# A change to a kernel

A Trainium2 kernel in Tile. Each change is traced through the code before it is run; then its result is given, and at the end why.

## The inputs

From the reference program:

~~~python
D_MODEL = 1024
BATCH = 1
SEQ = 256
DEPTH = 2
N_MIXERS = 4
EPS = 1e-6
F32 = jnp.float32
OUT_SCALE = 0.5
A_HEADS = 4
A_DQK = 128
A_DV = 256
A_CHUNK = 64
A_IN = 2 * A_HEADS * A_DQK + 2 * A_HEADS * A_DV + 2 * A_HEADS
B_HEADS = 8
B_DH = 128
B_BLOCK = 256
B_TOPK = 3
B_QBLOCK = 128
ROPE_THETA = 500000.0
ROPE_DIMS = B_DH // 4
B_IN = 3 * B_HEADS * B_DH
C_HEADS = 4
C_DK = D_MODEL // C_HEADS
C_DV = 2 * C_DK
C_CHUNK = 128
C_ROPE_THETA = 10000.0
C_IN = 2 * C_HEADS * C_DK + 2 * C_HEADS * C_DV
D_RNN = D_MODEL
D_BLOCKS = 4
D_BW = D_RNN // D_BLOCKS
D_CONV = 4
LRU_C = 8.0
D_FF = ((8 * D_MODEL // 3 + 255) // 256) * 256
N_LAYERS_A = len(range(0, DEPTH, N_MIXERS))
N_LAYERS_B = len(range(1, DEPTH, N_MIXERS))
N_LAYERS_C = len(range(2, DEPTH, N_MIXERS))
N_LAYERS_D = len(range(3, DEPTH, N_MIXERS))
kernel_name = 'interleaved_mlstm_moba_retention_rglru_trunk'
~~~

The reference program's inputs, by name, type and shape:

~~~text
x: float32 [1, 256, 1024]
positions: int32 [1, 256]
norm_mix: float32 [2, 1024]
norm_ffn: float32 [2, 1024]
ffn_w_in: float32 [2, 1024, 5632]
ffn_w_out: float32 [2, 2816, 1024]
a_w_in: float32 [1, 1024, 3080]
a_b_gates: float32 [1, 8]
a_g_out: float32 [1, 4, 256]
a_w_out: float32 [1, 1024, 1024]
b_w_in: float32 [1, 1024, 3072]
b_g_q: float32 [1, 128]
b_g_k: float32 [1, 128]
b_w_out: float32 [1, 1024, 1024]
c_w_in: float32 [0, 1024, 6144]
c_g_out: float32 [0, 4, 512]
c_w_out: float32 [0, 2048, 1024]
d_w_in: float32 [0, 1024, 2048]
d_conv_w: float32 [0, 4, 1024]
d_conv_b: float32 [0, 1024]
d_w_gates: float32 [0, 4, 256, 512]
d_b_gates: float32 [0, 4, 512]
d_lru: float32 [0, 1024]
d_w_out: float32 [0, 1024, 1024]
~~~

## The kernel

This version passes the check below. Parts that the changes do not touch are left out, as marked.

~~~python
import heapq
import math
from contextlib import ExitStack
import numpy as np
import concourse.bass as bass
import concourse.tile as tile
from concourse import mybir
from concourse._compat import with_exitstack
F32 = mybir.dt.float32
F16 = mybir.dt.float16
BF16 = mybir.dt.bfloat16
I32 = mybir.dt.int32
AF = mybir.ActivationFunctionType
ALU = mybir.AluOpType
AX = mybir.AxisListType
PSUM = bass.MemoryType.PSUM
P = 128
D = 1024
KD = D // P
S = 256
NT = S // P
EPS = 1e-6
BIG = -1.0e30
WS = 2048.0
AS = 16.0
HS = 1.0 / 4.0
PS = AS * WS
A_H, A_DK, A_DV = 4, 128, 256
A_SQ, A_SV = A_H * A_DK, A_H * A_DV
B_H, B_DH = 8, 128
ROPE_HALF = 16
ROPE_THETA = 500000.0
D_FF = 2816
NFF = D_FF // P
PSC = 1024.0
PA = 16.0
KS = 16.0
A_SCALE = PA * A_DK ** -0.5 / (AS * AS)
DL = {
    "norm": 0.24, "warm": 10, "warm2": 1, "cs": 5.1, "cm": 5.47,
    "mc": 43.69, "args": 13.6, "argn": 1.86, "head1": 2.09, "head0": 10, "headn": 1.87, "atta": 4.34, "zg": 7.18,
}
RAWBUFS, WBUFS = 5, 8
START = [
    ("square", 0), ("rms", 0), ("flip", 0, 0), ("flip", 0, 1), ("square", 1), ("gain",), ("rms", 1), ("uh", 0, 0),
    ("wl", 0), ("ul", 0, 0), ("v", 0, 0), ("flip", 1, 0), ("flip", 1, 1), ("wh", 3), ("wh", 1), ("wh", 2),
    ("wl", 1), ("uh", 1, 0), ("wl", 2), ("ul", 1, 0), ("v", 0, 1), ("v", 0, 2), ("wh", 6), ("v", 1, 0), ("wl", 3),
# ... lines 48 to 51 left out
class Pace:
    def __init__(self):
        self.now, self.jobs, self.n, self.busy, self.hook = 0.0, [], 0, False, None
        self.free = dict(ACT=0.0, DVE=0.0, POOL=0.0, DMA=0.0)
        self.input = self.end = 0.0
        self.chains, self.waiting = [], []
    def work(self, engine, us, lag=0.1):
        self.free[engine] = max(self.now, self.free[engine], self.input) + us
        self.end = self.free[engine] + lag
        if self.input:
            self.input = self.end
    def due(self, engine, us):
        return any(c.todo[0][0] == engine and c.ready < self.now + us for c in self.chains if c.todo)
    def when(self, test, fn):
        job = [0.0, 0, fn]
        self.waiting.append((test, job))
        return job
    def later(self, us, fn):
        job = [self.now + us, self.n, fn]
        self.n += 1
        heapq.heappush(self.jobs, job)
        return job
    def finish(self, job):
        if job[2] is not None:
            fn, job[2] = job[2], None
            busy, self.busy = self.busy, True
            fn()
            self.busy = busy
    def spend(self, us):
        self.now += us
        if self.busy:
            return
        if self.hook is not None:
            self.hook()
        for test, job in list(self.waiting):
            if job[2] is None or test():
                self.waiting.remove((test, job))
                self.finish(job)
        while self.jobs and self.jobs[0][0] <= self.now:
            self.finish(heapq.heappop(self.jobs))
class Chain:
    def __init__(self, pace, todo, lands=False):
        self.pace, self.todo, self.lands, self.ready = pace, list(todo), lands, pace.end
        pace.chains.append(self)
        self.arm()
    def arm(self):
        self.job = self.pace.later(self.ready - 0.3 - self.pace.now, self.step)
    def step(self):
        pace = self.pace
        fn = self.todo.pop(0)[1]
        pace.input = max(self.ready, pace.now)
        fn()
        self.ready, pace.input = pace.end, 0.0
        if self.todo:
            self.arm()
        else:
            pace.chains.remove(self)
    def finish(self):
        while self.todo:
            self.pace.finish(self.job)
    def through(self):
        return not self.todo and self.pace.now >= self.ready
class Engine:
    COST = dict(ACT=(0.14, 1270.0), DVE=(0.1, 960.0), POOL=(0.15, 440.0))
    def __init__(self, engine, name, pace):
        self.engine, self.name, self.pace = engine, name, pace
# ... lines 118 to 121 left out
        def run(*args, **kw):
            n = max(math.prod(x.shape[1:]) for x in list(args) + list(kw.values()) if hasattr(x, "shape"))
            a, b = self.COST[self.name]
            us = a + n / b + (0.1 if kw.get("accum_out") is not None else 0.0)
            if kw.get("op") == ALU.pow:
                us = 1.04
            self.pace.work(self.name, us)
            return fn(*args, **kw)
        return run
class Counted:
    def __init__(self, nc, pace):
        self.nc, self.vector, self.scalar, self.gpsimd = (
            nc, Engine(nc.vector, "DVE", pace), Engine(nc.scalar, "ACT", pace), Engine(nc.gpsimd, "POOL", pace))
    def __getattr__(self, name):
        return getattr(self.nc, name)
def in_queue_order(tc):
    last = {}
    for i in list(tc.nc.cur_bb.bb.instructions):
        if i.engine in last:
            tc.add_manual_dep(i, last[i.engine].name,
                              mybir.DependencyInfo(mybir.DependencyClass.NoSync, mybir.DependencyReason.DATA),
                              reason="queue order")
        last[i.engine] = i
@with_exitstack
def trunk(ctx: ExitStack, tc: tile.TileContext, a: dict, out: bass.AP):
    pace = Pace()
    nc = Counted(tc.nc, pace)
    const = ctx.enter_context(tc.tile_pool(name="const", bufs=1))
    wpool = ctx.enter_context(tc.tile_pool(name="wpool", bufs=1))
    act = ctx.enter_context(tc.tile_pool(name="act", bufs=2))
    small = ctx.enter_context(tc.tile_pool(name="small", bufs=4))
    px = ctx.enter_context(tc.tile_pool(name="px", bufs=4, space=PSUM))
    py = ctx.enter_context(tc.tile_pool(name="py", bufs=4, space=PSUM))
    def xbank(name):
        return px.tile([P, 512], F32, tag="x", name=name)
    def ybank(name):
        return py.tile([P, 512], F32, tag="y", name=name)
    def mm(dst, lhsT, rhs, start, stop):
        nc.tensor.matmul(dst, lhsT, rhs, start=start, stop=stop)
    wa, wb = a["a_w_in"][0], a["b_w_in"][0]
    VCOL, OCOL, GCOL = 2 * A_SQ, 2 * A_SQ + A_SV, 2 * A_SQ + 2 * A_SV
    SB = B_H * B_DH
    def k4(raw):
        return raw.rearrange("p (k n) -> p k n", k=4)
    def in_rows(w, col, half):
        rows = w[half * 512:(half + 1) * 512, col:col + 512].rearrange("(k p) n -> p k n", p=P)
        return lambda raw: [(k4(raw)[:, k, :], rows[:, k, :]) for k in range(4)]
    def ffn_rows(w, f, half):
        src = [w[half * 512:(half + 1) * 512, g * D_FF + f * 256:g * D_FF + (f + 1) * 256].rearrange("(k p) n -> p k n", p=P)
               for g in range(2)]
        return lambda raw: [(k4(raw)[:, 2 * k:2 * k + 2, g * 256:(g + 1) * 256], src[g][:, 2 * k:2 * k + 2, :])
                            for k in range(2) for g in range(2)]
    def out_rows(w, i):
        rows = w[i * 256:(i + 1) * 256, :].rearrange("(k p) n -> p k n", p=P)
        return lambda raw: [(raw[:, (2 * k + n) * 512:(2 * k + n + 1) * 512], rows[:, k, n * 512:(n + 1) * 512])
                            for k in range(2) for n in range(2)]
    specs = []
    for w, cols in ((wa, (VCOL, 0, A_SQ, VCOL + 512, OCOL, OCOL + 512)), (wb, [g * SB + i * 512 for i, g in
                    ((0, 0), (0, 1), (1, 0), (1, 1), (0, 2), (1, 2))])):
        l = 0 if w is wa else 1
        specs += [in_rows(w, c, half) for c in cols for half in range(2)]
        specs += [out_rows((a["a_w_out"], a["b_w_out"])[l][0], i) for i in range(KD // 2)]
        specs += [ffn_rows(a["ffn_w_in"][l], f, half) for f in range(NFF // 2) for half in range(2)]
        specs += [out_rows(a["ffn_w_out"][l], i) for i in range(NFF // 2)]
    class Weights:
        def __init__(self):
            self.raws, self.parts = [], []
            self.highs = self.lows = self.taken = self.freed = 0
            self.hold, self.owed, self.landed, self.split = False, 0, {}, {}
            self.quarters = []
        def load(self, whole=True):
            i = len(self.raws)
            raw = wpool.tile([P, 2048], F32, tag="raw", bufs=RAWBUFS, name=f"raw{i}")
            self.raws.append(raw)
            self.quarters += [(i, view, src) for view, src in specs[i](raw)]
            while whole and self.quarters:
                self.quarter()
        def quarter(self):
            i, view, src = self.quarters.pop(0)
            nc.sync.dma_start(view, src)
            pace.work("DMA", 0.73)
            self.landed[i] = pace.end + 2.2
        def half(self, n):
            return slice(n % 2 * 1024, (n % 2 + 1) * 1024)
        def high(self):
            i, sl = self.highs // 2, self.half(self.highs)
            if i == len(self.parts):
                self.parts.append([wpool.tile([P, 2048], F16, tag=f"w{x}", bufs=WBUFS, name=f"w{x}{i}") for x in "hl"])
            nc.scalar.activation(self.parts[i][0][:, sl], self.raws[i][:, sl], AF.Copy, scale=WS)
            self.split[self.highs] = pace.end
            self.highs += 1
        def low(self):
            i, sl = self.lows // 2, self.half(self.lows)
            h, l = self.parts[i]
            nc.vector.scalar_tensor_tensor(l[:, sl], self.raws[i][:, sl], WS, h[:, sl], op0=ALU.mult, op1=ALU.subtract)
            self.lows += 1
            self.owed += 1 - self.lows % 2
        def load_owed(self, whole=False):
            if self.owed and len(self.raws) < len(specs):
                self.load(whole)
                self.owed -= 1
        def loaded(self, i):
            return i < len(self.raws) and not any(q[0] <= i for q in self.quarters) and self.landed.get(i, 0.0) < pace.now + 0.3
        def ahead(self):
            for _ in range(2):
                if not self.quarters:
                    self.load_owed()
                if self.quarters and pace.free["DMA"] < pace.now + 0.5:
                    self.quarter()
            if self.hold:
                return
            lead = self.lows // 2 - self.taken
            near, room = (0.7, 0.35) if lead < 3 else (1.6, 0.2) if lead < 5 else (3.0, 0.0)
            if self.lows < self.highs and pace.free["DVE"] <= pace.now + room and self.split[self.lows] < pace.now + 0.3 \
                    and (lead < 2 or not pace.due("DVE", near)):
                self.low()
            if self.highs < 2 * (self.freed + WBUFS) and pace.free["ACT"] <= pace.now + room \
                    and self.loaded(self.highs // 2) and (lead < 2 or not pace.due("ACT", near)):
                self.high()
        def take(self, n):
            while self.lows < 2 * (self.taken + n):
                if len(self.raws) < self.lows // 2 + 2:
                    self.load_owed(True)
                while self.quarters and self.quarters[0][0] <= self.lows // 2:
                    self.quarter()
                if self.lows == self.highs:
                    self.high()
                self.low()
            res = self.parts[self.taken:self.taken + n]
            self.taken += n
            return res
        def take_k(self, n, k):
            ps = [(h.rearrange("p (k n) -> p k n", k=k), l.rearrange("p (k n) -> p k n", k=k)) for h, l in self.take(n)]
            return [(h[:, j, :], l[:, j, :]) for h, l in ps for j in range(k)]
        def free(self, n):
            self.freed += n
    ws = Weights()
    ident = const.tile([P, P], F32, name="ident")
# ... lines 260 to 262 left out
    rows_mix = const.tile([KD, P], F32, name="rows_mix")
    zero16 = act.tile([P, 1024], F16, tag="n16", bufs=2, name="zero16")[:, 0:512]
    nc.vector.memset(zero16, 0.0)
    zerob = const.tile([P, P], BF16, name="zerob")
    nc.gpsimd.memset(zerob, 0.0)
    mhalf = const.tile([P, 8], F32, name="mhalf")
    nc.vector.memset(mhalf, -0.5)
    hres = [const.tile([P, D], F32, name=f"x{t}") for t in range(NT)]
# ... lines 271 to 274 left out
    for half in range(2):
        raw = wpool.tile([P, 2048], F32, tag="raw", bufs=RAWBUFS, name=f"raw{half}")
# ... lines 277 to 282 left out
    for _ in range(RAWBUFS - 2):
        ws.load()
    warm = ybank("warm")
    for _ in range(DL['warm']):
        mm(warm, zero16[:, 0:P], zero16, True, True)
    def gain_cols(name, rows, n):
        b = ybank(name)
        nc.tensor.transpose(b[:, 0:n], rows[0:n, :], ident[0:n, 0:n])
        cols = const.tile([P, n], F32, name=f"cols_{name}")
        return b, cols
    def bcast_row(dst, src, n):
        nc.gpsimd.dma_start(dst, bass.AP(tensor=src.tensor, offset=src.offset, ap=[[0, P], [1, n]]))
    def new_u(name):
        both = act.tile([P, KD, 2, S], F16, tag="u16", bufs=1, name=f"u16_{name}")
        return both[:, :, 0, :], both[:, :, 1, :], both
    def square_half(t, n, ss):
        junk = act.tile([P, 512], F32, tag="junk", bufs=1, name="junk")
        nc.scalar.activation(junk, hres[t][:, n * 512:(n + 1) * 512], AF.Square, accum_out=ss[:, n:n + 1])
    def residual_half(t, n, bank, scale, ss=None):
        sl = slice(n * 512, (n + 1) * 512)
        nc.vector.scalar_tensor_tensor(hres[t][:, sl], bank, scale, hres[t][:, sl], op0=ALU.mult, op1=ALU.add)
        if ss is not None:
            square_half(t, n, ss)
    def new_ss(t):
        return small.tile([P, 2], F32, name="ss")
    def rms_factor(ss):
        s1 = small.tile([P, 1], F32, name="s1")
        nc.vector.tensor_scalar(s1, ss[:, 0:1], ss[:, 1:2], D * EPS, op0=ALU.add, op1=ALU.add)
        r = small.tile([P, 1], F32, name="r")
        nc.gpsimd.tensor_tensor(r, s1, mhalf[:, 0:1], op=ALU.pow)
        return r
    def rms(name, t, ss, engine):
        r = rms_factor(ss)
        un = act.tile([P, D], F32, tag="u", name=f"u_{name}")
        for j in range(2):
            sl = slice(j * 512, (j + 1) * 512)
            engine.tensor_scalar(un[:, sl], hres[t][:, sl], r, 1.0, op0=ALU.mult, op1=ALU.mult)
        return un
    def gain_row(src):
        grow = act.tile([P, D], F32, tag="grow", bufs=1, name="grow")
        bcast_row(grow, src, D)
        return grow
    def norm(name, t, ss, grow, u):
        r = rms_factor(ss)
        un = act.tile([P, D], F32, tag="u", name=f"u_{name}{t}")
        c = math.sqrt(D) * AS
        def rest():
            for j in range(2):
                sl = slice(j * 512, (j + 1) * 512)
                v = un[:, sl].rearrange("p (k n) -> p k n", k=4)
                n16 = new16()
                h, l = (n16.rearrange("p (k x s) -> p k x s", k=4, x=2)[:, :, x, :] for x in range(2))
                nc.scalar.activation(h, v, AF.Copy, scale=c)
                nc.vector.scalar_tensor_tensor(l, v, c, h, op0=ALU.mult, op1=ALU.subtract)
                flip16(u[2][:, 4 * j:4 * j + 4, :, t * P:(t + 1) * P].rearrange("p k x s -> p (k x) s"),
                       n16)
        for j in range(2):
            sl = slice(j * 512, (j + 1) * 512)
            nc.vector.scalar_tensor_tensor(un[:, sl], hres[t][:, sl], r, grow[:, sl], op0=ALU.mult, op1=ALU.mult)
        return pace.later(DL['norm'], rest)
    def transpose4(pt, src):
        for i in range(4):
            nc.tensor.transpose(pt[:, i * P:(i + 1) * P], src[:, i * P:(i + 1) * P], ident)
        pace.spend(0.44)
    def split_cols(dh, dl, pt, gcols, k0, t, part):
        sl = slice(t * P, (t + 1) * P)
        for i in range(4):
            src, g, h = pt[:, i * P:(i + 1) * P], gcols[:, k0 + i:k0 + i + 1], dh[:, k0 + i, sl]
            if part == "uh":
                nc.scalar.activation(h, src, AF.Copy, scale=g)
            else:
                nc.vector.scalar_tensor_tensor(dl[:, k0 + i, sl], src, g, h, op0=ALU.mult, op1=ALU.subtract)
    def flip16(dst, src):
        nc.sync.dma_start(dst, src, transpose=True)
        pace.work("DMA", 1.9, 1.3)
    def new16():
        return act.tile([P, 1024], F16, tag="n16", bufs=2, name="n16")
    def parts16(dst, src, engine):
        nc.scalar.activation(dst[:, 0, :], src, AF.Copy)
        engine.tensor_tensor(dst[:, 1, :], src, dst[:, 0, :], op=ALU.subtract)
    def two_parts(dst, src, scale):
        nc.scalar.activation(dst[0], src, AF.Copy, scale=scale)
        nc.vector.scalar_tensor_tensor(dst[1], src, scale, dst[0], op0=ALU.mult, op1=ALU.subtract)
    def proj_tok(dst, u, w, t, ks=range(KD)):
        uh, ul, _ = u
        sl = slice(t * P, (t + 1) * P)
        n = dst.shape[-1]
        for k in ks:
            wh, wl = w[k]
            mm(dst, uh[:, k, sl], wh, k == 0, False)
            mm(dst, uh[:, k, sl], wl, False, False)
            mm(dst, ul[:, k, sl], wh, False, k == KD - 1)
            pace.spend(3 * (n / 2400 + 0.0025))
    def acc_chunk(banks, yh, yl, w, t, first, last, ns=(0, 1)):
        wh, wl = w
        sl = slice(t * P, (t + 1) * P)
        for lhs, rhs, s0, s1 in ((yh, wh, first, False), (yh, wl, False, False), (yl, wh, False, last)):
            for n in ns:
                mm(banks[n], lhs[:, sl], rhs[:, n * 512:(n + 1) * 512], s0, s1)
        pace.spend(0.647 * len(ns))
    u = new_u("a")
    for half in range(2):
        h = wpool.tile([P, 2048], F16, tag="wh", bufs=WBUFS, name=f"wh{half}")
        l = wpool.tile([P, 2048], F16, tag="wl", bufs=WBUFS, name=f"wl{half}")
        ws.parts.append((h, l))
    ws.highs = ws.lows = 4
    w = ws.take_k(2, 4)
    bv0 = [xbank(f"av0{t}") for t in range(NT)]
    def split_chunk(k, op):
        raw = k4(ws.raws[k // 4])[:, k % 4, :]
        if op == "wh":
            nc.scalar.activation(w[k][0], raw, AF.Copy, scale=WS)
        else:
            nc.vector.scalar_tensor_tensor(w[k][1], raw, WS, w[k][0], op0=ALU.mult, op1=ALU.subtract)
    ss = [new_ss(t) for t in range(NT)]
# ... lines 398 to 401 left out
    for _ in range(DL['warm2']):
        mm(warm, zero16[:, 0:P], zero16, True, True)
    un, pts = {}, {}
# ... lines 405 to 429 left out
    pool_a = tc.tile_pool(name="pa", bufs=1)
    pa = pool_a.__enter__()
    gr = pa.tile([P, KD, 8], F32, name="gr")
    nc.gpsimd.dma_start(gr, wa[:, GCOL:].rearrange("(k p) n -> p k n", p=P))
    bgate = pa.tile([P, 8], F32, name="bgate")
    bcast_row(bgate, a["a_b_gates"][0], 8)
    triu = pa.tile([P, P], F32, name="triu")
    ones = pa.tile([P, P], F32, name="ones")
# ... lines 438 to 440 left out
    gout = pa.tile([P, A_SV], F32, name="gout")
    bcast_row(gout, a["a_g_out"][0], A_SV)
    neg_st = pa.tile([P, P], BF16, name="neg_st")
    nc.gpsimd.affine_select(out=neg_st, in_=zerob, pattern=[[1, P]], compare_op=ALU.is_ge, fill=BIG,
                            base=0, channel_multiplier=-1)
    neg_ts = const.tile([P, P], BF16, name="neg_ts")
    nc.gpsimd.affine_select(out=neg_ts, in_=zerob, pattern=[[-1, P]], compare_op=ALU.is_ge, fill=BIG,
                            base=0, channel_multiplier=1)
    identb = const.tile([P, P], BF16, name="identb")
    nc.gpsimd.tensor_copy(identb, ident)
    sel = pa.tile([96, A_H, P], BF16, name="sel")
    m3 = pa.tile([96, S], BF16, name="m3")
# ... lines 453 to 457 left out
    zrow = pa.tile([A_H, S], F32, name="zrow")
    nc.gpsimd.memset(zrow, 0.0)
    va = [pa.tile([P, NT, A_SV], F16, name=f"va{x}") for x in "hl"]
    ones16 = pa.tile([P, 1], F16, name="ones16")
    nc.gpsimd.memset(ones16, 1.0 / PA)
    posi = const.tile([P, NT], I32, name="posi")
    nc.gpsimd.dma_start(posi, a["positions"].rearrange("b (t p) -> p (b t)", p=P))
    gqk = const.tile([P, 2, B_DH], F32, name="gqk")
    bcast_row(gqk[:, 0, :], a["b_g_q"][0], B_DH)
    bcast_row(gqk[:, 1, :], a["b_g_k"][0], B_DH)
    def v_evac(i, t, b):
        two_parts([x[:, t, i * 512:(i + 1) * 512] for x in va], b, 1.0 / WS)
    for t in range(NT):
        v_evac(0, t, bv0[t])
    gh = pa.tile([P, KD, 8], F16, name="gh")
    gl = pa.tile([P, KD, 8], F16, name="gl")
    gate = pa.tile([P, NT, 8], F32, name="gate")
    def g4(name):
        return pa.tile([P, NT, A_H], F32, name=name)
# ... lines 477 to 494 left out
    def cumsum(lf):
        pf = ybank("pf")
        mm(pf[:, 0:A_H], triu, lf[:, 0, :], True, True)
        mm(pf[:, A_H:2 * A_H], ones, lf[:, 0, :], True, False)
        mm(pf[:, A_H:2 * A_H], triu, lf[:, 1, :], False, True)
        nc.vector.tensor_copy(fcum, pf[:, 0:2 * A_H].rearrange("p (t h) -> p t h", t=NT))
        nc.vector.tensor_tensor(acol, gi, fcum, op=ALU.subtract)
    mrow = []
    def cummax():
# ... lines 504 to 506 left out
        m, r1 = (pa.tile([A_H, S], F32, name=n) for n in ("mrow", "mrest"))
        part = pa.tile([A_H, S], BF16, name="part")
# ... lines 509 to 515 left out
    def maxcol():
        pm = ybank("pm")
        for t in range(NT):
            nc.tensor.transpose(pm[:, t * A_H:(t + 1) * A_H], mrow[0][:, t * P:(t + 1) * P], ident[0:A_H, 0:A_H])
        nc.vector.tensor_tensor(mcol, fcum, pm[:, 0:2 * A_H].rearrange("p (t h) -> p t h", t=NT), op=ALU.add)
        nc.scalar.activation(em, mcol, AF.Exp, scale=-1.0)
    wt = pa.tile([P, A_H, 384], F32, name="wt")
    def decay(h):
        b = ybank(f"arg{h}")
        mm(b[:, 0:256], sel[:, h, :], m3, True, False)
        mm(b[:, 0:128], identb, neg_st, False, True)
        mm(b[:, 256:384], sel[:, h, :], m3[:, P:], True, False)
        mm(b[:, 256:384], identb, neg_st, False, True)
        nc.scalar.activation(wt[:, h, 0:256], b[:, 0:256], AF.Exp, bias=acol[:, 0, h:h + 1])
        nc.scalar.activation(wt[:, h, 256:384], b[:, 256:384], AF.Exp, bias=acol[:, 1, h:h + 1])
        pace.spend(0.3)
    aT = [pa.tile([P, 2 * A_H, S], F16, name=f"{n}T") for n in "qk"]
    def qk_done(g, t, b):
        n16 = new16()
        two_parts([n16[:, x * 512:(x + 1) * 512] for x in range(2)], b, 1.0 / WS)
        flip16(aT[g][:, :, t * P:(t + 1) * P], n16)
# ... lines 537 to 552 left out
    zg = pa.tile([P, NT, A_SV], F32, name="zg")
    def scores(h):
        for job in (cs, cm, mc, args[h]):
# ... lines 556 to 562 left out
        pt = pa.tile([P, 384], F32, tag="pt", bufs=2, name="pt")
        nc.vector.scalar_tensor_tensor(pt, b[:, 0:384], A_SCALE, wt[:, h, :], op0=ALU.mult, op1=ALU.mult)
        p16 = pa.tile([P, 2, 384], F16, tag="p16", bufs=2, name="p16")
        parts16(p16, pt, nc.vector)
        return p16
    def attend_a(h, pt):
        nb = ybank(f"num{h}")
        den = xbank(f"den{h}")
        sl = slice(h * A_DV, (h + 1) * A_DV)
# ... lines 572 to 584 left out
        ssq = small.tile([P, NT], F32, name="ssq")
        for t in range(NT):
            junk = act.tile([P, 512], F32, tag="junk", bufs=1, name="junk")
            nc.scalar.activation(junk[:, :A_DV], nb[:, t * A_DV:(t + 1) * A_DV], AF.Square, accum_out=ssq[:, t:t + 1])
        dm = small.tile([P, NT], F32, name="dm")
        nc.vector.scalar_tensor_tensor(dm, den[:, 0:NT], -1.0, em[:, :, h], op0=ALU.mult, op1=ALU.max)
        nc.vector.tensor_tensor(dm, den[:, 0:NT], dm, op=ALU.max)
        rd = small.tile([P, NT], F32, name="rd")
        nc.vector.reciprocal(rd, dm)
        q1 = small.tile([P, NT], F32, name="q1")
# ... lines 595 to 598 left out
        cc = small.tile([P, NT], F32, name="cc")
        nc.gpsimd.tensor_tensor(cc, q1, rd, op=ALU.mult)
        def scale():
            for t in range(NT):
                sl = slice(h * A_DV, (h + 1) * A_DV)
                nc.vector.scalar_tensor_tensor(zg[:, t, sl], nb[:, t * A_DV:(t + 1) * A_DV], cc[:, t:t + 1], gout[:, sl],
                                               op0=ALU.mult, op1=ALU.mult)
        zjobs[h] = pace.later(DL['zg'], scale)
    ajobs, zjobs, sjobs = {}, {}, {}
    def head(h):
        pt = scores(h)
        ajobs[h] = pace.later(DL['atta'], lambda: attend_a(h, pt))
    for i in range(2):
        if i == 1:
            w = ws.take_k(2, 4)
            for t in range(NT):
                b = xbank(f"av1{t}")
# ... lines 616 to 618 left out
        for h in (2 * i, 2 * i + 1):
            sjobs[h] = pace.later(DL[f'head{i}'] + DL['headn'] * (h % 2), lambda h=h: head(h))
    yT = pa.tile([P, 2, KD, S], F16, name="yT")
    yjobs = {}
    def y_part(i, t, b):
        sg = pa.tile([P, 512], F32, tag="sg", bufs=2, name=f"sg{i}{t}")
        nc.scalar.activation(sg, b, AF.Sigmoid, scale=1.0 / PS)
        def gated():
            for h in (2 * i, 2 * i + 1):
                for jobs in (sjobs, ajobs, zjobs):
                    pace.finish(jobs[h])
            nc.vector.scalar_tensor_tensor(sg, sg, math.sqrt(A_DV) * AS, zg[:, t, i * 512:(i + 1) * 512],
                                           op0=ALU.mult, op1=ALU.mult)
        y16 = new16().rearrange("p (x n) -> p x n", x=2)
        def low():
            nc.vector.tensor_tensor(y16[:, 1, :], sg, y16[:, 0, :], op=ALU.subtract)
            flip16(yT[:, i, :, t * P:(t + 1) * P], y16.rearrange("p x n -> p (x n)"))
        yjobs[i, t] = Chain(pace, [("DVE", gated), ("ACT", lambda: nc.scalar.activation(y16[:, 0, :], sg, AF.Copy)), ("DVE", low)], True)
    for i in range(2):
        w = ws.take_k(2, 4)
        for t in range(NT):
            b = xbank(f"ao{i}{t}")
            proj_tok(b, u, w, t)
            y_part(i, t, b)
        ws.free(2)
    def out_proj(name, y, ready, u_next, grow):
        w = []
        banks = [[xbank(f"{name}o{t}{n}") for n in range(2)] for t in range(NT)]
        def part(t, ks, ns=(0, 1)):
            for k in ks:
                if len(w) <= k:
                    w.extend(ws.take_k(1, 2))
                ready(t, k)
                acc_chunk(banks[t], *y(k), w[k], t, k == 0, k == KD - 1, ns)
        half = KD // 2
        part(0, range(half))
        part(1, range(half), (0,))
        part(0, range(half, KD))
        ss = new_ss(0)
        for n in range(2):
            residual_half(0, n, banks[0][n], 1.0 / PS, ss)
        j0 = norm(name, 0, ss, grow, u_next)
        ss = new_ss(1)
        for n in range(2):
            part(1, range(half if n == 0 else 0, KD), (n,))
            ws.hold = True
            residual_half(1, n, banks[1][n], 1.0 / PS, ss)
        pace.finish(j0)
        ws.free(4)
        return norm(name, 1, ss, grow, u_next)
    def ready_a(t, k):
        yjobs[k // 4, t].finish()
    grow = gain_row(a["norm_ffn"][0])
    u = new_u("f0")
    j1 = out_proj("a", lambda k: (yT[:, k // 4, k % 4], yT[:, k // 4, 4 + k % 4]), ready_a, u, grow)
    pool_a.__exit__(None, None, None)
    def ffn(l, u, j1, u_next, grow, middle):
        pool_f = tc.tile_pool(name=f"pf{l}", bufs=1)
        pfp = pool_f.__enter__()
        hT = pfp.tile([P, NFF // 2, 4, S], F16, name=f"h{l}")
        def hid(k):
            return hT[:, k // 2, k % 2], hT[:, k // 2, 2 + k % 2]
        def hidden(f, t, w):
            b = (xbank, ybank)[t](f"gu{l}{f}{t}")
            proj_tok(b, u, w, t)
            sg = pfp.tile([P, 256], F32, tag="fsg", bufs=2, name=f"fsg{l}{f}{t}")
            nc.scalar.activation(sg, b[:, 0:256], AF.Silu, scale=1.0 / PS)
            hf = pfp.tile([P, 256], F32, tag="fh", bufs=4, name=f"fh{l}{f}{t}")
            h16 = new16()[:, 0:512]
            h2 = h16.rearrange("p (x n) -> p x n", x=2)
            def prod():
                nc.vector.scalar_tensor_tensor(hf, b[:, 256:512], HS / PS, sg, op0=ALU.mult, op1=ALU.mult)
            def low():
                nc.vector.tensor_tensor(h2[:, 1, :], hf, h2[:, 0, :], op=ALU.subtract)
                flip16(hT[:, f, :, t * P:(t + 1) * P], h16)
            hjobs[f, t] = Chain(pace, [("DVE", prod), ("ACT", lambda: nc.scalar.activation(h2[:, 0, :], hf, AF.Copy)), ("DVE", low)])
        hjobs = {}
        w = [ws.take_k(2, 4) for _ in range(2)]
        for t in range(NT):
            if t == 1:
                pace.finish(j1)
                ws.hold = False
            for f in range(2):
                hidden(f, t, w[f])
                if t == 1:
                    ws.free(2)
        for f in range(2, NFF // 2):
            w = ws.take_k(2, 4)
            for t in range(NT):
                hidden(f, t, w)
            ws.free(2)
            if f == 2 and middle is not None:
                middle()
        banks = [[xbank(f"f{l}o{t}{n}") for n in range(2)] for t in range(NT)]
        npc, tail = NFF // 2, 4
        for i in range(npc - tail):
            w = ws.take_k(1, 2)
            for j in range(2):
                k = 2 * i + j
                for t in range(NT):
                    hjobs[k // 2, t].finish()
                    acc_chunk(banks[t], *hid(k), w[j], t, k == 0, False)
            ws.free(1)
        w = ws.take_k(tail, 2)
        k0 = NFF - 2 * tail
        scale = 1.0 / (WS * HS)
        orow = out.rearrange("b s d -> (b s) d")
        job = None
        for t in range(NT):
            last_layer = u_next is None
            ss = None if last_layer else new_ss(t)
            for ns in ((0, 1),) if t == 0 else ((0,), (1,)):
                for j in range(2 * tail):
                    k = k0 + j
                    hjobs[k // 2, t].finish()
                    acc_chunk(banks[t], *hid(k), w[j], t, False, k == NFF - 1, ns)
                if t == 1:
                    ws.hold = True
                for n in ns:
                    residual_half(t, n, banks[t][n], scale, ss)
                    if last_layer:
                        sl = slice(n * 512, (n + 1) * 512)
                        nc.sync.dma_start(orow[t * P:(t + 1) * P, sl], hres[t][:, sl])
            if not last_layer:
                if job is not None:
                    pace.finish(job)
                job = norm(f"f{l}", t, ss, grow, u_next)
        ws.free(tail)
        pool_f.__exit__(None, None, None)
        return job
    ng = 2
    pos = const.tile([P, NT], F32, name="pos")
    inv = const.tile([P, ROPE_HALF], F32, name="inv")
    gq = const.tile([P, B_DH], F32, name="gq")
    tab = const.tile([P, ng, NT, 4, ROPE_HALF], F32, name="tab")
    def rope_tables():
# ... lines 755 to 759 left out
        ang = small.tile(shp, F32, name="ang")
# ... lines 761 to 766 left out
        for off, shift in ((0.0, 0.0), (0.25, math.pi / 2)):
            kk = small.tile(shp, F32, name=f"kk{len(res)}")
# ... lines 769 to 771 left out
            rr = small.tile(shp, F32, name=f"rr{len(res)}")
# ... lines 773 to 778 left out
            sn = small.tile(shp, F32, name=f"sn{len(res)}")
            nc.scalar.activation(sn, rr, AF.Sin)
            res.append(sn)
        sin, cos = res
        for g in range(ng):
# ... lines 784 to 791 left out
        nc.gpsimd.memset(gq[:, 0:2 * ROPE_HALF], sc)
        nc.gpsimd.tensor_tensor(gq[:, 2 * ROPE_HALF:], gqk[:, 0, 2 * ROPE_HALF:], gqk[:, 1, 2 * ROPE_HALF:], op=ALU.mult)
        nc.gpsimd.tensor_scalar(gq[:, 2 * ROPE_HALF:], gq[:, 2 * ROPE_HALF:], sc, 1.0, op0=ALU.mult, op1=ALU.mult)
    def middle():
        pace.later(1.0, rope_tables)
    u_next = new_u("b")
    j1 = ffn(0, u, j1, u_next, gain_row(a["norm_mix"][1]), middle)
    u = u_next
    pool_b = tc.tile_pool(name="pb", bufs=1)
    pb = pool_b.__enter__()
    qkT = [pb.tile([P, 2, 8, S], F16, name=f"b{n}T") for n in "qk"]
    vb = [pb.tile([P, NT, D], F16, name=f"vb{x}") for x in "hl"]
    tjobs = {}
    def qk_norm(g, i, t, b):
        sq = act.tile([P, 512], F32, tag="junk", bufs=1, name="sq")
        ss = small.tile([P, 4], F32, name="ss4")
        for h in range(4):
            sl = slice(h * B_DH, (h + 1) * B_DH)
            nc.scalar.activation(sq[:, sl], b[:, sl], AF.Square, accum_out=ss[:, h:h + 1])
        c = 1.0 if g == 0 else KS ** -2
        pace.input = pace.end
        nc.gpsimd.tensor_scalar(ss, ss, B_DH * EPS * PS * PS, c, op0=ALU.add, op1=ALU.mult)
        rs = small.tile([P, 4], F32, name="rs4")
        nc.gpsimd.tensor_tensor(rs, ss, mhalf[:, 0:4], op=ALU.pow)
        pace.input = 0.0
        qn = pb.tile([P, 4, B_DH], F32, tag="qn", bufs=3, name="qn")
        src = qn.rearrange("p h d -> p (h d)")
        n16 = new16().rearrange("p (x n) -> p x n", x=2)
        def scale():
            for h in range(4):
                bh = b[:, h * B_DH:(h + 1) * B_DH]
                if g == 0:
                    nc.vector.scalar_tensor_tensor(qn[:, h, :], bh, rs[:, h:h + 1], gq, op0=ALU.mult, op1=ALU.mult)
                else:
                    nc.scalar.activation(qn[:, h, :], bh, AF.Copy, scale=rs[:, h:h + 1])
        def rotate():
            H = ROPE_HALF
            t1 = pb.tile([P, 4, 2, 2 * H], F32, tag="t1", bufs=2, name="t1")
            shp = [P, 4, 2, 2 * H]
            nc.vector.tensor_tensor(t1, qn[:, :, 0:2 * H].unsqueeze(2).to_broadcast(shp),
                                    tab[:, g, t].rearrange("p (a b) n -> p a (b n)", a=2).unsqueeze(1).to_broadcast(shp),
                                    op=ALU.mult)
            for o in range(2):
                nc.vector.tensor_tensor(qn[:, :, o * H:(o + 1) * H], t1[:, :, 0, o * H:(o + 1) * H],
                                        t1[:, :, 1, (1 - o) * H:(2 - o) * H], op=ALU.add)
        def high():
            nc.scalar.activation(n16[:, 0, :], src, AF.Copy)
        def low():
            nc.vector.tensor_tensor(n16[:, 1, :], src, n16[:, 0, :], op=ALU.subtract)
            flip16(qkT[g][:, i, :, t * P:(t + 1) * P], n16.rearrange("p x n -> p (x n)"))
        tjobs[g, i, t] = Chain(pace, [("DVE" if g == 0 else "ACT", scale), ("DVE", rotate), ("ACT", high), ("DVE", low)], True)
    vjobs, last = {}, [0.0]
    def parts_chain(dst, src, scale):
        nc.scalar.activation(dst[0], src, AF.Copy, scale=scale)
        return Chain(pace, [("DVE", lambda: nc.vector.scalar_tensor_tensor(dst[1], src, scale, dst[0],
                                                                           op0=ALU.mult, op1=ALU.subtract))])
    def v_done(i, t, b):
        vjobs[i, t] = parts_chain([x[:, t, i * 512:(i + 1) * 512] for x in vb], b, 1.0 / WS)
    pts = {}
    def softmax(h):
        for t in range(NT):
            for g in range(2):
                tjobs[g, h // 4, t].finish()
        b = ybank(f"s{h}")
        (qh, ql), (kh, kl) = [(x[:, h // 4, h % 4], x[:, h // 4, 4 + h % 4]) for x in qkT]
        for t in range(NT):
            dst = b[:, t * P:t * P + (t + 1) * P]
            sl, ks = slice(t * P, (t + 1) * P), slice(0, (t + 1) * P)
            mm(dst, qh[:, sl], kh[:, ks], True, False)
            mm(dst, qh[:, sl], kl[:, ks], False, False)
            mm(dst, ql[:, sl], kh[:, ks], False, False)
            mm(b[:, 2 * t * P:(2 * t + 1) * P], identb, neg_ts, False, True)
        pace.spend(0.6)
        mx = small.tile([P, NT], F32, name="mx")
        p = pb.tile([P, 384], F32, tag="p", bufs=4, name="p")
        sm = small.tile([P, NT], F32, name="sm")
        rs = small.tile([P, NT], F32, name="rsm")
        p16 = pb.tile([P, 2, 384], F16, tag="p16", bufs=3, name="p16")
        cols = (slice(0, 128), slice(128, 384))
        def biggest():
            for t in range(NT):
                nc.vector.tensor_reduce(mx[:, t:t + 1], b[:, cols[t]], axis=AX.X, op=ALU.max, negate=True)
        def exps():
            for t in range(NT):
                nc.scalar.activation(p[:, cols[t]], b[:, cols[t]], AF.Exp, bias=mx[:, t:t + 1], accum_out=sm[:, t:t + 1])
        def factor():
            nc.vector.tensor_scalar(sm, sm, 1.0 / PSC, None, op0=ALU.mult)
            nc.vector.reciprocal(rs, sm)
        def high():
            for t in range(NT):
                nc.scalar.activation(p16[:, 0, cols[t]], p[:, cols[t]], AF.Copy, scale=rs[:, t:t + 1])
        def low():
            for t in range(NT):
                nc.vector.scalar_tensor_tensor(p16[:, 1, cols[t]], p[:, cols[t]], rs[:, t:t + 1], p16[:, 0, cols[t]],
                                               op0=ALU.mult, op1=ALU.subtract)
            pT = pb.tile([P, 2, 3, P], F16, tag="pT", bufs=6, name=f"pT{h}")
            flip16(pT.rearrange("p x c s -> p (x c) s"), p16.rearrange("p x n -> p (x n)"))
            pts[h] = [pT[:, x].rearrange("p c s -> p (c s)") for x in range(2)]
        last[0] = pace.now
        pace.end = pace.now + 0.15
        fjobs[h] = Chain(pace, [("DVE", biggest), ("ACT", exps), ("DVE", factor), ("ACT", high), ("DVE", low)], True)
    fjobs = {}
    oh = pb.tile([P, KD, S], F16, name="oh")
    ol = pb.tile([P, KD, S], F16, name="ol")
    def attend_b(hp):
        b = ybank(f"o{hp}")
        for j in range(2):
# ... lines 899 to 905 left out
            for st, mv, n in ((0, 0, 0), (0, 1, 1), (1, 0, 2)):
                mm(b[:, c + P:c + S], vb[st][:, 1, sl], pts[h][mv][:, 256:384], False, n == 2)
        pace.spend(1.0)
        parts[hp] = parts_chain([x[:, 2 * hp:2 * hp + 2, :] for x in (oh, ol)], b.rearrange("p (h s) -> p h s", h=2), 1.0 / PSC)
    sjobs, ojobs, parts = {}, {}, {}
    def scores_when(h):
        chains = [tjobs[g, h // 4, t] for g in range(2) for t in range(NT)]
        return lambda: all(c.through() for c in chains) and pace.now >= last[0] + 1.7
    def outputs_when(hp):
        def test():
            return all(2 * hp + j in fjobs and fjobs[2 * hp + j].through() for j in range(2)) \
                and all((hp // 2, t) in vjobs and vjobs[hp // 2, t].through() for t in range(NT))
        return test
    for i in range(2):
        ww = {}
        order = [(0, 0), (1, 0), (0, 1), (1, 1)] if i == 0 else [(0, 0), (0, 1), (1, 0), (1, 1)]
        for g, t in order:
            if g not in ww:
                ww[g] = ws.take_k(2, 4)
            if i == 0 and t == 1 and g == 0:
                pace.finish(j1)
                ws.hold = False
            b = xbank(f"b{g}{i}{t}")
            proj_tok(b, u, ww[g], t)
            qk_norm(g, i, t, b)
            if t == 1:
                ws.free(2)
        for h in range(4 * i, 4 * i + 4):
            sjobs[h] = pace.when(scores_when(h), lambda h=h: softmax(h))
    for i in range(2):
        w = ws.take_k(2, 4)
        for t in range(NT):
            b = xbank(f"bv{i}{t}")
# ... lines 939 to 941 left out
        for hp in (2 * i, 2 * i + 1):
            ojobs[hp] = pace.when(outputs_when(hp), lambda hp=hp: attend_b(hp))
    def ready_b(t, k):
        pace.finish(ojobs[k // 2])
        parts[k // 2].finish()
    grow = gain_row(a["norm_ffn"][1])
    u = new_u("f1")
    j1 = out_proj("b", lambda k: (oh[:, k, :], ol[:, k, :]), ready_b, u, grow)
# ... lines 950 to 952 left out
_INS = ["x", "positions", "norm_mix", "norm_ffn", "ffn_w_in", "ffn_w_out", "a_w_in", "a_b_gates", "a_g_out",
        "a_w_out", "b_w_in", "b_g_q", "b_g_k", "b_w_out"]
def kernel(**inputs):
# ... lines 956 to 959 left out
    for name in _INS:
        x = np.ascontiguousarray(inputs[name])
        arrays[f"in_{name}"] = x
        args[name] = nc.dram_tensor(f"in_{name}", x.shape, mybir.dt.from_np(x.dtype), kind="ExternalInput").ap()
    out = nc.dram_tensor("out_0", (1, S, D), F32, kind="ExternalOutput").ap()
# ... lines 965 to 969 left out
~~~

## The check

Each version is built for the chip and then run in the instruction-level simulator with its race detector on. The run must end, and the outputs must be finite and agree with the reference within bounds. A version can fail by a data race, a semaphore race, a deadlock, NaN or inf, wrong values, a read of memory that it has not written, or a refusal by the build. The simulator fills memory that was never written with NaN and refuses most reads of bytes that still belong to an earlier tile. Tile gives a tile its slot at its first write; tiles of one tag take their slots in the order in which the code first writes them, while other ready work may be reordered; a deadlock over slots is found when the kernel is built. The race detector takes semaphore waits and drains, with what follows from them, as order. Queue order serves between TensorE's matmuls and transposes, except in the row-tile case below; on another engine it does not order a compute instruction's write after an earlier compute instruction's read, whatever the distance. It also counts as data races, when nothing orders them, two engines on one PSUM bank and 32-partition quadrant, reads included; two matmuls from different row tiles of one tiling mode into one bank and quadrant; and two Pool instructions in which different Q7 cores both read or both write the same 16 partitions, the cores being counted from each operand's start partition. A wait on an engine's compute instruction covers its earlier compute instructions. Most reads of SBUF or PSUM bytes last written under another tensor's name are refused, padding included.

## Change 1, to the kernel above

~~~diff
--- before.py
+++ after.py
@@ -37,7 +37,7 @@
 KS = 16.0
 A_SCALE = PA * A_DK ** -0.5 / (AS * AS)
 DL = {
-    "norm": 0.24, "warm": 10, "warm2": 1, "cs": 5.1, "cm": 5.47,
+    "warm": 10, "warm2": 1, "cs": 5.1, "cm": 5.47,
     "mc": 43.69, "args": 13.6, "argn": 1.86, "head1": 2.09, "head0": 10, "headn": 1.87, "atta": 4.34, "zg": 7.18,
 }
 RAWBUFS, WBUFS = 5, 8
@@ -187,7 +187,7 @@
         def __init__(self):
             self.raws, self.parts = [], []
             self.highs = self.lows = self.taken = self.freed = 0
-            self.hold, self.owed, self.landed, self.split = False, 0, {}, {}
+            self.owed, self.landed, self.split = 0, {}, {}
             self.quarters = []
         def load(self, whole=True):
             i = len(self.raws)
@@ -228,10 +228,8 @@
                     self.load_owed()
                 if self.quarters and pace.free["DMA"] < pace.now + 0.5:
                     self.quarter()
-            if self.hold:
-                return
             lead = self.lows // 2 - self.taken
-            near, room = (0.7, 0.35) if lead < 3 else (1.6, 0.2) if lead < 5 else (3.0, 0.0)
+            near, room = (0.7, 0.35) if lead < 4 else (1.6, 0.2) if lead < 6 else (3.0, 0.0)
             if self.lows < self.highs and pace.free["DVE"] <= pace.now + room and self.split[self.lows] < pace.now + 0.3 \
                     and (lead < 2 or not pace.due("DVE", near)):
                 self.low()
@@ -309,7 +307,9 @@
         s1 = small.tile([P, 1], F32, name="s1")
         nc.vector.tensor_scalar(s1, ss[:, 0:1], ss[:, 1:2], D * EPS, op0=ALU.add, op1=ALU.add)
         r = small.tile([P, 1], F32, name="r")
+        pace.input = pace.end
         nc.gpsimd.tensor_tensor(r, s1, mhalf[:, 0:1], op=ALU.pow)
+        pace.input = 0.0
         return r
     def rms(name, t, ss, engine):
         r = rms_factor(ss)
@@ -323,23 +323,36 @@
         bcast_row(grow, src, D)
         return grow
     def norm(name, t, ss, grow, u):
-        r = rms_factor(ss)
         un = act.tile([P, D], F32, tag="u", name=f"u_{name}{t}")
         c = math.sqrt(D) * AS
-        def rest():
-            for j in range(2):
-                sl = slice(j * 512, (j + 1) * 512)
-                v = un[:, sl].rearrange("p (k n) -> p k n", k=4)
-                n16 = new16()
-                h, l = (n16.rearrange("p (k x s) -> p k x s", k=4, x=2)[:, :, x, :] for x in range(2))
+        r, halves = [], []
+        def factor():
+            r.append(rms_factor(ss))
+        def split():
+            halves.extend(half(j) for j in range(2))
+        def half(j):
+            sl = slice(j * 512, (j + 1) * 512)
+            v = un[:, sl].rearrange("p (k n) -> p k n", k=4)
+            n16 = []
+            def scale():
+                nc.vector.scalar_tensor_tensor(un[:, sl], hres[t][:, sl], r[0], grow[:, sl], op0=ALU.mult, op1=ALU.mult)
+            def parts():
+                return (n16[0].rearrange("p (k x s) -> p k x s", k=4, x=2)[:, :, x, :] for x in range(2))
+            def high():
+                n16.append(new16())
+                h, l = parts()
                 nc.scalar.activation(h, v, AF.Copy, scale=c)
+            def low():
+                h, l = parts()
                 nc.vector.scalar_tensor_tensor(l, v, c, h, op0=ALU.mult, op1=ALU.subtract)
-                flip16(u[2][:, 4 * j:4 * j + 4, :, t * P:(t + 1) * P].rearrange("p k x s -> p (k x) s"),
-                       n16)
-        for j in range(2):
-            sl = slice(j * 512, (j + 1) * 512)
-            nc.vector.scalar_tensor_tensor(un[:, sl], hres[t][:, sl], r, grow[:, sl], op0=ALU.mult, op1=ALU.mult)
-        return pace.later(DL['norm'], rest)
+                flip16(u[2][:, 4 * j:4 * j + 4, :, t * P:(t + 1) * P].rearrange("p k x s -> p (k x) s"), n16[0])
+            return Chain(pace, [("DVE", scale), ("ACT", high), ("DVE", low)], True)
+        first = Chain(pace, [("DVE", factor), ("POOL", split)], True)
+        def finish():
+            first.finish()
+            for c in halves:
+                c.finish()
+        return finish
     def transpose4(pt, src):
         for i in range(4):
             nc.tensor.transpose(pt[:, i * P:(i + 1) * P], src[:, i * P:(i + 1) * P], ident)
@@ -629,11 +642,14 @@
                     pace.finish(jobs[h])
             nc.vector.scalar_tensor_tensor(sg, sg, math.sqrt(A_DV) * AS, zg[:, t, i * 512:(i + 1) * 512],
                                            op0=ALU.mult, op1=ALU.mult)
-        y16 = new16().rearrange("p (x n) -> p x n", x=2)
+        y16 = []
+        def high():
+            y16.append(new16())
+            nc.scalar.activation(y16[0][:, 0:512], sg, AF.Copy)
         def low():
-            nc.vector.tensor_tensor(y16[:, 1, :], sg, y16[:, 0, :], op=ALU.subtract)
-            flip16(yT[:, i, :, t * P:(t + 1) * P], y16.rearrange("p x n -> p (x n)"))
-        yjobs[i, t] = Chain(pace, [("DVE", gated), ("ACT", lambda: nc.scalar.activation(y16[:, 0, :], sg, AF.Copy)), ("DVE", low)], True)
+            nc.vector.tensor_tensor(y16[0][:, 512:1024], sg, y16[0][:, 0:512], op=ALU.subtract)
+            flip16(yT[:, i, :, t * P:(t + 1) * P], y16[0])
+        yjobs[i, t] = Chain(pace, [("DVE", gated), ("ACT", high), ("DVE", low)], True)
     for i in range(2):
         w = ws.take_k(2, 4)
         for t in range(NT):
@@ -653,17 +669,16 @@
         half = KD // 2
         part(0, range(half))
         part(1, range(half), (0,))
-        part(0, range(half, KD))
         ss = new_ss(0)
         for n in range(2):
+            part(0, range(half, KD), (n,))
             residual_half(0, n, banks[0][n], 1.0 / PS, ss)
         j0 = norm(name, 0, ss, grow, u_next)
         ss = new_ss(1)
         for n in range(2):
             part(1, range(half if n == 0 else 0, KD), (n,))
-            ws.hold = True
             residual_half(1, n, banks[1][n], 1.0 / PS, ss)
-        pace.finish(j0)
+        j0()
         ws.free(4)
         return norm(name, 1, ss, grow, u_next)
     def ready_a(t, k):
@@ -672,7 +687,7 @@
     u = new_u("f0")
     j1 = out_proj("a", lambda k: (yT[:, k // 4, k % 4], yT[:, k // 4, 4 + k % 4]), ready_a, u, grow)
     pool_a.__exit__(None, None, None)
-    def ffn(l, u, j1, u_next, grow, middle):
+    def ffn(l, u, j1, u_next, gain, middle):
         pool_f = tc.tile_pool(name=f"pf{l}", bufs=1)
         pfp = pool_f.__enter__()
         hT = pfp.tile([P, NFF // 2, 4, S], F16, name=f"h{l}")
@@ -684,21 +699,25 @@
             sg = pfp.tile([P, 256], F32, tag="fsg", bufs=2, name=f"fsg{l}{f}{t}")
             nc.scalar.activation(sg, b[:, 0:256], AF.Silu, scale=1.0 / PS)
             hf = pfp.tile([P, 256], F32, tag="fh", bufs=4, name=f"fh{l}{f}{t}")
-            h16 = new16()[:, 0:512]
-            h2 = h16.rearrange("p (x n) -> p x n", x=2)
+            h2 = []
             def prod():
                 nc.vector.scalar_tensor_tensor(hf, b[:, 256:512], HS / PS, sg, op0=ALU.mult, op1=ALU.mult)
+            def high():
+                h2.append(new16()[:, 0:512])
+                nc.scalar.activation(h2[0][:, 0:256], hf, AF.Copy)
             def low():
-                nc.vector.tensor_tensor(h2[:, 1, :], hf, h2[:, 0, :], op=ALU.subtract)
-                flip16(hT[:, f, :, t * P:(t + 1) * P], h16)
-            hjobs[f, t] = Chain(pace, [("DVE", prod), ("ACT", lambda: nc.scalar.activation(h2[:, 0, :], hf, AF.Copy)), ("DVE", low)])
+                nc.vector.tensor_tensor(h2[0][:, 256:512], hf, h2[0][:, 0:256], op=ALU.subtract)
+                flip16(hT[:, f, :, t * P:(t + 1) * P], h2[0])
+            hjobs[f, t] = Chain(pace, [("DVE", prod), ("ACT", high), ("DVE", low)])
         hjobs = {}
-        w = [ws.take_k(2, 4) for _ in range(2)]
+        w = []
         for t in range(NT):
             if t == 1:
-                pace.finish(j1)
-                ws.hold = False
+                j1()
+                grow = gain_row(gain) if gain is not None else None
             for f in range(2):
+                if t == 0:
+                    w.append(ws.take_k(2, 4))
                 hidden(f, t, w[f])
                 if t == 1:
                     ws.free(2)
@@ -719,7 +738,7 @@
                     hjobs[k // 2, t].finish()
                     acc_chunk(banks[t], *hid(k), w[j], t, k == 0, False)
             ws.free(1)
-        w = ws.take_k(tail, 2)
+        w = []
         k0 = NFF - 2 * tail
         scale = 1.0 / (WS * HS)
         orow = out.rearrange("b s d -> (b s) d")
@@ -730,10 +749,10 @@
             for ns in ((0, 1),) if t == 0 else ((0,), (1,)):
                 for j in range(2 * tail):
                     k = k0 + j
+                    if len(w) <= j:
+                        w += ws.take_k(1, 2)
                     hjobs[k // 2, t].finish()
                     acc_chunk(banks[t], *hid(k), w[j], t, False, k == NFF - 1, ns)
-                if t == 1:
-                    ws.hold = True
                 for n in ns:
                     residual_half(t, n, banks[t][n], scale, ss)
                     if last_layer:
@@ -741,7 +760,7 @@
                         nc.sync.dma_start(orow[t * P:(t + 1) * P, sl], hres[t][:, sl])
             if not last_layer:
                 if job is not None:
-                    pace.finish(job)
+                    job()
                 job = norm(f"f{l}", t, ss, grow, u_next)
         ws.free(tail)
         pool_f.__exit__(None, None, None)
@@ -795,7 +814,7 @@
     def middle():
         pace.later(1.0, rope_tables)
     u_next = new_u("b")
-    j1 = ffn(0, u, j1, u_next, gain_row(a["norm_mix"][1]), middle)
+    j1 = ffn(0, u, j1, u_next, a["norm_mix"][1], middle)
     u = u_next
     pool_b = tc.tile_pool(name="pb", bufs=1)
     pb = pool_b.__enter__()
@@ -816,7 +835,7 @@
         pace.input = 0.0
         qn = pb.tile([P, 4, B_DH], F32, tag="qn", bufs=3, name="qn")
         src = qn.rearrange("p h d -> p (h d)")
-        n16 = new16().rearrange("p (x n) -> p x n", x=2)
+        n16 = []
         def scale():
             for h in range(4):
                 bh = b[:, h * B_DH:(h + 1) * B_DH]
@@ -835,10 +854,11 @@
                 nc.vector.tensor_tensor(qn[:, :, o * H:(o + 1) * H], t1[:, :, 0, o * H:(o + 1) * H],
                                         t1[:, :, 1, (1 - o) * H:(2 - o) * H], op=ALU.add)
         def high():
-            nc.scalar.activation(n16[:, 0, :], src, AF.Copy)
+            n16.append(new16())
+            nc.scalar.activation(n16[0][:, 0:512], src, AF.Copy)
         def low():
-            nc.vector.tensor_tensor(n16[:, 1, :], src, n16[:, 0, :], op=ALU.subtract)
-            flip16(qkT[g][:, i, :, t * P:(t + 1) * P], n16.rearrange("p x n -> p (x n)"))
+            nc.vector.tensor_tensor(n16[0][:, 512:1024], src, n16[0][:, 0:512], op=ALU.subtract)
+            flip16(qkT[g][:, i, :, t * P:(t + 1) * P], n16[0])
         tjobs[g, i, t] = Chain(pace, [("DVE" if g == 0 else "ACT", scale), ("DVE", rotate), ("ACT", high), ("DVE", low)], True)
     vjobs, last = {}, [0.0]
     def parts_chain(dst, src, scale):
@@ -923,8 +943,7 @@
             if g not in ww:
                 ww[g] = ws.take_k(2, 4)
             if i == 0 and t == 1 and g == 0:
-                pace.finish(j1)
-                ws.hold = False
+                j1()
             b = xbank(f"b{g}{i}{t}")
             proj_tok(b, u, ww[g], t)
             qk_norm(g, i, t, b)
~~~

### Trace

1. Hunks in order.
- `DL` loses `"norm"`.
- `Weights` loses `hold`, and `ahead()` loses its early return. The lead thresholds move to 4 and 6 (tags `raw`, `wh`, `wl`).
- `rms_factor` wraps the pow in `pace.input`.
- `norm` becomes a factor/split chain plus two half chains (tags `u`, `n16`, `ss`, `s1`, `r`, `grow`, `u16`), and returns a function.
- `y_part`, `hidden` and `qk_norm` call `new16()` inside `high`.
- `out_proj` does `part(0, 4..7)` per bank `n`.
- `ffn` takes `gain` and loads `grow` after `j1()`. It takes its first and tail weights lazily.
- Callers use `j0()`, `j1()` and `job()`.

2. Names. Does any printed line still use `ws.hold`, `DL['norm']` or `pace.finish(j1)`? `DL['norm']` was used only in the old `norm`. The four users of its return value are `j0()`, `j1()` in `ffn`, `job()` and `j1()` in layer B, and all now call it. Lines 950 to 952, which call `ffn` for layer 1, are left out. The parameter keeps its position, so a positional call still fits. Nothing printed is stale.

3. `Chain` mechanics. `first` holds `factor`, then `split`. Step 1 pops `factor`, which sets `r[0]`, and arms again. Step 2 pops `split`, which builds `halves[0]` and `halves[1]`; each arms its own job. `finish()` drains `first` before it iterates `halves`, so the list is filled by then. A job that has run has `job[2] = None`, so its later pop from the heap does nothing. In `finish`, `for c in halves` binds a local `c` and leaves the scale `c` seen by `high` and `low` alone. Each `half(j)` call has its own `sl`, `v` and `n16`. Every stage therefore runs exactly once, in the order scale, high, low.

4. Deferred reads in `norm`. Could `hres[t]`, `grow`, `ss` or `r` be overwritten in code before `scale` is emitted?
- `hres[t]` is next written by the next block's `residual_half`. In `out_proj`, `j0()` precedes the t=1 norm, and the t=1 norm is drained by `j1()` in `ffn` before the tail. The tail's t=1 norm is drained by `j1()` in layer B.
- `ss`, `s1` and `r` have 4 buffers, and at most two norms' `ss` are live.
- `un` has tag `u` with 2 buffers. `j0()` or `job()` emits all of t=0 before the t=1 norm is created.

No write comes ahead of these reads.

5. `grow`, bufs=1. A new `gain_row` written before an old `scale` is emitted would make the Pool queue wait on an instruction that itself needs the later pow on Pool. The old call, `gain_row(a["norm_mix"][1])` as an argument to `ffn`, would now come while the t=1 norm is pending. The diff moves it: `j1()` is followed by `grow = gain_row(gain) if gain is not None else None`. For layer B, `grow = gain_row(a["norm_ffn"][1])` comes after the `j1()` in the projection loop. The new DMA thus waits only on readers emitted before it. The tail norm uses this `grow` after t=1 of the first loop, where it is already assigned.

6. `u` readiness. `hidden(f, 0, ...)` reads `u` columns 0 to 127, written by the t=0 flips that `j0()` emits. `hidden(f, 1, ...)` follows `j1()`. In layer B the order is (0,0), (1,0), then `j1()`, then (0,1). The t=0 columns come from `job()` in the tail. All 8 k columns are covered, since half j writes `4*j:4*j+4`. No `u` column is read unwritten.

7. `n16` contents. In `norm`, `h` is x=0 and `l` is x=1 of the k,x,s view; together they cover 1024 columns, and the flip reads 1024. In `y_part` and `qk_norm`, columns 0:512 come from ACT and 512:1024 from DVE. In `hidden`, 0:256 and 256:512 are written and the flip reads 512. These are the same bytes as the old rearranged views.

8. `n16` slots, bufs=2. A slot is given at the first write, so moving the `new16()` call into `high` leaves the first-write order of those three users as it was. `norm` is different: the old `rest` emitted high, low and flip together, while the two halves now hold two slots at once. Can a third `high` be emitted while both are open, with DVE work in front of their `low` that needs later ACT work?
- t=1 norm of `out_proj`: `factor` goes out within about 1 us, and the pow is charged 1.04 us. Scales are 0.63 us each, highs 0.54 us, lows 0.63 us. `low` of half 1 is emitted about 5 us after creation.
- The first hidden bank takes 8 × 0.648 = 5.2 us of `spend`. Its `high` comes only after a Silu and `prod`, so near 6 us or later.
- If `take_k` has to split weights first, the norm slips by about 4 us. Then the hidden chain's `high` goes out ahead of the norm's highs. Its `low` is armed 0.3 us before that `high` ends, ahead of the second half's `high`.

This margin is by modelled time, with weight splits free to intrude now that `hold` is gone, so it is not proved by construction.

9. The other overlaps.
- t=0 norm in `out_proj`: 2.6 + 5.2 us pass before `j0()`, and `yjobs` were created at least 7 us earlier.
- Tail t=0 norm: 10.4 us pass before `job()`, and the hidden chains are long drained.
- Tail t=1 norm: 5.2 us pass before the first `qk_norm`, whose `high` follows squares, pow, scale and rotate.

No third open slot appears in these.

10. Weights without `hold`. `ahead` still requires `self.highs < 2 * (self.freed + WBUFS)`, so part i reuses the slot of part i-8, whose matmuls were emitted before `free`. `take` may pass that gate, but `taken - freed` stays at 4 or below in the two lazy places. `load_owed` runs only after a `low` that finishes a raw, so raw slots also wait backwards. In the first loop, `w.append(ws.take_k(2, 4))` gives w[0] and w[1] before t=1 reads them. In the tail, `w += ws.take_k(1, 2)` fires at j = 0, 2, 4, 6, giving the same 8 entries, all present for t=1.

11. PSUM. `part(0, range(half, KD), (n,))` finishes bank n with k=7 as `last`; `first` was set at k=0 in the earlier part. DVE reads `banks[0][0]` while TensorE writes `banks[0][1]`: the Trainium skill's PSUM page makes collisions a matter of bank × quadrant, and these are two banks. The `first_mm` clear is confined to its own bank. `w` reaches 8 entries on the n=0 pass and is reused for n=1.

12. Engines. The operands of `norm` are unchanged: DVE and ACT on SBUF, with a pow on Pool in SBUF. The transposes all remain on `nc.sync`, one stream, so the hazard of two transposing streams on the skill's DMA page does not arise.

13. Weighing. No certain fault is found. The riskiest new access is the pair of open `n16` tiles in `norm`, kept clear by the chains' order and by `j0()`, `j1()` and `job()`. The deferred `grow` read is closed by `j1()` before `gain_row(gain)`. The remaining risk is a slot deadlock found by the build. The forecast is a pass.

Verdict before the run: it passes the check (chance of passing: 84 in 100).

### Result

The version passed the check.

## Why change 1 passed

A near version deadlocked:

~~~text
DeadlockException: Deadlock detected!
Tile grow_1293 (needed by I-1294, InstDMACopy from kernel.py::292) is waiting for a slot of tag 'grow' (without tag= or offset=, a tile's tag is its name) of pool 'act' (bufs=1); all of that tag's slots are held by grow_1115.
If the tiles on a line above must be live at the same time, raise bufs= for their tag or give some of them another tag.
  line 979, in kernel: with tile.TileContext(nc) as tc:
~~~

From that version to this one (the hunks that bear on the fault; 3 others are left out):

~~~diff
--- before.py
+++ after.py
@@ -685,5 +688,5 @@
     j1 = out_proj("a", lambda k: (yT[:, k // 4, k % 4], yT[:, k // 4, 4 + k % 4]), ready_a, u, grow)
     pool_a.__exit__(None, None, None)
-    def ffn(l, u, j1, u_next, grow, middle):
+    def ffn(l, u, j1, u_next, gain, middle):
         pool_f = tc.tile_pool(name=f"pf{l}", bufs=1)
         pfp = pool_f.__enter__()
@@ -712,4 +715,5 @@
             if t == 1:
                 j1()
+                grow = gain_row(gain) if gain is not None else None
             for f in range(2):
                 if t == 0:
@@ -811,5 +815,5 @@
         pace.later(1.0, rope_tables)
     u_next = new_u("b")
-    j1 = ffn(0, u, j1, u_next, gain_row(a["norm_mix"][1]), middle)
+    j1 = ffn(0, u, j1, u_next, a["norm_mix"][1], middle)
     u = u_next
     pool_b = tc.tile_pool(name="pb", bufs=1)
~~~

The easiest place to break is the single `grow` slot (`bufs=1`). `norm` now emits its reads of `grow` later: `scale` waits for `factor`, which issues the Pool pow through `rms_factor`. At the end of `out_proj("a", ...)` the t=1 norm is only a pending chain.

The near version evaluated `gain_row(a["norm_mix"][1])` as an argument of `ffn`, so the Pool DMA into the new `grow` was emitted before that norm was drained. Its message says `grow_1293`, needed by an `InstDMACopy`, waits for the slot held by `grow_1115`. Likely these are the `norm_mix[1]` and `norm_ffn[0]` rows. The old tile is released only after its last `scale`. That needs `r`, whose pow was still to be emitted on Pool, behind the waiting DMA: a cycle.

Here `j1()` first emits whatever is still pending of factor, and of scale, high and low for both halves; only then comes `grow = gain_row(gain) if gain is not None else None`. In layer B, `gain_row(a["norm_ffn"][1])` also follows `j1()`. The rule is in the message (all slots of the tag held) and in the code order.

The earlier kernel also passed `gain_row` as an argument, but its `norm` emitted `rms_factor` and both reads of `grow` at once.

On a chip. No chip run of this version is shown, and a pass in the simulator leaves that open.

The trace in hindsight. The forecast was right. Step 5 decided it: it named the argument form, the pow behind the DMA on Pool, and `j1()` as the protection, which is what the near version's message bears out. One small slip, step 8: "armed 0.3 us before that `high` ends"; `ready` is `pace.end`, which includes the 0.1 lag, so the job falls due about 0.2 us before ACT's modelled end. Its 5.2 us (8 × 0.6475) recounts. Step 8's doubt over two open `n16` tiles is settled for this build by the pass, though only modelled time argued it. Step 2 rested on left-out lines for the layer 1 call of `ffn`.

To carry over. When a function's reads are deferred into chained jobs, check each reload of a one-slot tag they read: where queue order is pinned, as here, any old reader on the reload's queue, and any instruction on that queue that the old readers depend on, must be emitted before the reload.
